# Reordered tensor-engine output-projection start in the last attention head, and reordered softmax steps on the vector engine in the other heads

A Trainium2 kernel in raw Bass, reviewed for correctness before it was run.

## The reference

~~~python
import math
import jax, jax.numpy as jnp
from jax import lax
import numpy as np
D_MODEL = 2048
BATCH = 1
SEQ = 1024
DEPTH = 1
MIX_WIDTH = D_MODEL
LRU_WIDTH = MIX_WIDTH // 2
LRU_BLOCKS = 8
LRU_BLOCK_DIM = LRU_WIDTH // LRU_BLOCKS
CONV_WIDTH = 4
LRU_C = 8.0
ATT_WIDTH = MIX_WIDTH - LRU_WIDTH
ATT_HEADS = 8
HEAD_DIM = ATT_WIDTH // ATT_HEADS
KV_LATENT = 256
IDX_HEADS = 16
IDX_DIM = 64
INDEX_TOPK = 256
Q_BLOCK = 128
REL_BUCKETS = 32
REL_MAX_DIST = 128
EPS = 1e-6
IN_SIZES = (
    LRU_WIDTH,
    LRU_WIDTH,
    ATT_HEADS * HEAD_DIM,
    KV_LATENT,
    ATT_WIDTH,
    IDX_HEADS * IDX_DIM,
    IDX_DIM,
    IDX_HEADS,
)
IN_COLS = sum(IN_SIZES)
IN_SPLITS = tuple(int(v) for v in np.cumsum(IN_SIZES)[:-1])
kernel_name = "hymba_rglru_dsa_hybrid"
def _rmsnorm(x, g):
    x32 = x.astype(jnp.float32)
    y = x32 * lax.rsqrt(jnp.mean(x32 * x32, axis=-1, keepdims=True) + EPS)
    return (y * g.astype(jnp.float32)).astype(x.dtype)
def _layernorm(x, g, b):
    x32 = x.astype(jnp.float32)
    mu = jnp.mean(x32, axis=-1, keepdims=True)
    var = jnp.mean(jnp.square(x32 - mu), axis=-1, keepdims=True)
    y = (x32 - mu) * lax.rsqrt(var + EPS)
    return (y * g.astype(jnp.float32) + b.astype(jnp.float32)).astype(x.dtype)
def _t5_bucket(dist):
    n = jnp.maximum(dist, 0)
    max_exact = REL_BUCKETS // 2
    nf = jnp.maximum(n, 1).astype(jnp.float32)
    large = max_exact + (jnp.log(nf / max_exact) / math.log(REL_MAX_DIST / max_exact)
                         * (REL_BUCKETS - max_exact)).astype(jnp.int32)
    large = jnp.minimum(large, REL_BUCKETS - 1)
    return jnp.where(n < max_exact, n, large)
def _lru_combine(left, right):
    a1, b1 = left
    a2, b2 = right
    return a1 * a2, a2 * b1 + b2
def _rglru_branch(xa, conv_w, conv_b, wa, ba, wx, bx, lam):
    B, S, W = xa.shape
    xp = jnp.pad(xa, ((0, 0), (CONV_WIDTH - 1, 0), (0, 0)))
    xc = conv_b + sum(xp[:, j:j + S] * conv_w[j] for j in range(CONV_WIDTH))
    xb = xc.reshape(B, S, LRU_BLOCKS, LRU_BLOCK_DIM)
    r = jax.nn.sigmoid(jnp.einsum('bsgi,gij->bsgj', xb, wa).reshape(B, S, W) + ba)
    i = jax.nn.sigmoid(jnp.einsum('bsgi,gij->bsgj', xb, wx).reshape(B, S, W) + bx)
    log_a = -LRU_C * r.astype(jnp.float32) * jax.nn.softplus(-lam.astype(jnp.float32))
    a = jnp.exp(log_a)
    mult = jnp.sqrt(-jnp.expm1(2.0 * log_a))
    mult = jnp.where((jnp.arange(S) == 0)[None, :, None], 1.0, mult)
    bvals = mult * (i * xc).astype(jnp.float32)
    _, h = lax.associative_scan(_lru_combine, (a, bvals), axis=1)
    return h.astype(xa.dtype)
def _dsa_branch(q, ckv, qi, ki, wi, ckv_norm_g, ik_g, ik_b, w_uk, w_uv, rel_bias):
    B, S, _ = q.shape
    topk = min(INDEX_TOPK, S // 4)
    nblk = S // Q_BLOCK
    neg = jnp.finfo(jnp.float32).min
    q = q.reshape(B, S, ATT_HEADS, HEAD_DIM)
    q_abs = jnp.einsum('bshd,hdc->bshc', q, w_uk)
    c = _rmsnorm(ckv, ckv_norm_g)
    qi = qi.reshape(B, S, IDX_HEADS, IDX_DIM)
    ki = _layernorm(ki, ik_g, ik_b)
    wi = wi * (IDX_HEADS ** -0.5 * IDX_DIM ** -0.5)
    pos = jnp.arange(S, dtype=jnp.int32)
    def to_blocks(t):
        return jnp.moveaxis(t.reshape((B, nblk, Q_BLOCK) + t.shape[2:]), 1, 0)
    def block_fn(args):
        qa_b, qi_b, wi_b, pos_b = args
        s_idx = jnp.einsum('bqhd,bsd->bqhs', qi_b, ki).astype(jnp.float32)
        score = jnp.einsum('bqhs,bqh->bqs', jax.nn.relu(s_idx), wi_b.astype(jnp.float32))
        causal = pos[None, None, :] <= pos_b[None, :, None]
        score = jnp.where(causal, score, neg)
        _, sel = lax.top_k(score, topk)
        c_sel = jax.vmap(lambda cb, ib: cb[ib])(c, sel)
        logits = jnp.einsum('bqhc,bqkc->bqhk', qa_b, c_sel).astype(jnp.float32) * (HEAD_DIM ** -0.5)
        dist = pos_b[None, :, None] - sel
        bias = rel_bias[_t5_bucket(dist)].astype(jnp.float32)
        logits = logits + jnp.moveaxis(bias, -1, 2)
        logits = jnp.where((dist >= 0)[:, :, None, :], logits, neg)
        p = jax.nn.softmax(logits, axis=-1).astype(c.dtype)
        return jnp.einsum('bqhk,bqkc->bqhc', p, c_sel)
    o = lax.map(block_fn, (to_blocks(q_abs), to_blocks(qi), to_blocks(wi), pos.reshape(nblk, Q_BLOCK)))
    o = jnp.moveaxis(o, 0, 1).reshape(B, S, ATT_HEADS, KV_LATENT)
    out = jnp.einsum('bshc,hcd->bshd', o, w_uv)
    return out.reshape(B, S, ATT_WIDTH)
def setup_inputs(seed: int = 0) -> dict:
    key = jax.random.key(seed)
    ks = jax.random.split(key, 20)
    f32 = jnp.float32
    nrm = lambda k, shape, scale: jax.random.normal(k, shape, f32) * scale
    a0 = jax.random.uniform(ks[9], (DEPTH, LRU_WIDTH), f32, 0.9, 0.999)
    s0 = a0 ** (1.0 / LRU_C)
    lam = jnp.log(s0) - jnp.log1p(-s0)
    return {
        "x": nrm(ks[0], (BATCH, SEQ, D_MODEL), 1.0),
        "norm_g": 1.0 + nrm(ks[1], (DEPTH, D_MODEL), 0.02),
        "w_in": nrm(ks[2], (DEPTH, D_MODEL, IN_COLS), D_MODEL ** -0.5),
        "conv_w": nrm(ks[3], (DEPTH, CONV_WIDTH, LRU_WIDTH), CONV_WIDTH ** -0.5),
        "conv_b": nrm(ks[4], (DEPTH, LRU_WIDTH), 0.01),
        "lru_wa": nrm(ks[5], (DEPTH, LRU_BLOCKS, LRU_BLOCK_DIM, LRU_BLOCK_DIM), LRU_BLOCK_DIM ** -0.5),
        "lru_ba": nrm(ks[6], (DEPTH, LRU_WIDTH), 0.01),
        "lru_wx": nrm(ks[7], (DEPTH, LRU_BLOCKS, LRU_BLOCK_DIM, LRU_BLOCK_DIM), LRU_BLOCK_DIM ** -0.5),
        "lru_bx": nrm(ks[8], (DEPTH, LRU_WIDTH), 0.01),
        "lru_lambda": lam,
        "ckv_norm_g": 1.0 + nrm(ks[10], (DEPTH, KV_LATENT), 0.02),
        "idx_k_norm_g": 1.0 + nrm(ks[11], (DEPTH, IDX_DIM), 0.02),
        "idx_k_norm_b": nrm(ks[12], (DEPTH, IDX_DIM), 0.01),
        "w_uk": nrm(ks[13], (DEPTH, ATT_HEADS, HEAD_DIM, KV_LATENT), HEAD_DIM ** -0.5),
        "w_uv": nrm(ks[14], (DEPTH, ATT_HEADS, KV_LATENT, HEAD_DIM), KV_LATENT ** -0.5),
        "w_out": nrm(ks[15], (DEPTH, MIX_WIDTH, D_MODEL), MIX_WIDTH ** -0.5),
        "rel_bias": nrm(ks[16], (REL_BUCKETS, ATT_HEADS), 0.5),
        "final_norm_g": 1.0 + nrm(ks[17], (D_MODEL,), 0.02),
    }
def reference(x, norm_g, w_in, conv_w, conv_b, lru_wa, lru_ba, lru_wx, lru_bx, lru_lambda,
              ckv_norm_g, idx_k_norm_g, idx_k_norm_b, w_uk, w_uv, w_out, rel_bias, final_norm_g):
    for l in range(DEPTH):
        h = _rmsnorm(x, norm_g[l])
        proj = jnp.einsum('bsd,de->bse', h, w_in[l])
        xa, ga, q, ckv, gb, qi, ki, wi = jnp.split(proj, IN_SPLITS, axis=-1)
        ya = _rglru_branch(xa, conv_w[l], conv_b[l], lru_wa[l], lru_ba[l],
                           lru_wx[l], lru_bx[l], lru_lambda[l]) * jax.nn.silu(ga)
        yb = _dsa_branch(q, ckv, qi, ki, wi, ckv_norm_g[l], idx_k_norm_g[l], idx_k_norm_b[l],
                         w_uk[l], w_uv[l], rel_bias) * jax.nn.silu(gb)
        y = jnp.concatenate([ya, yb], axis=-1)
        x = x + jnp.einsum('bse,ed->bsd', y, w_out[l])
    return _rmsnorm(x, final_norm_g)
_drawn_inputs = setup_inputs
def setup_inputs(seed=0):
    import zlib
    import numpy as np
    out = dict(_drawn_inputs(seed))
    spreads = {}
    factors = {'norm_g': 4.841,
     'conv_b': 10.77,
     'lru_ba': 64.0,
     'lru_bx': 64.0,
     'ckv_norm_g': 8.0,
     'idx_k_norm_g': 8.0,
     'idx_k_norm_b': 8.0,
     'final_norm_g': 8.002}
    for name, (base, spread) in spreads.items():
        noise = np.random.default_rng([zlib.crc32(name.encode()), seed]).standard_normal(out[name].shape)
        drawn = base * np.exp(spread * noise) if base else spread * noise
        out[name] = __import__('jax').numpy.asarray(drawn.astype(out[name].dtype))
    for name, factor in factors.items():
        out[name] = (out[name] * factor).astype(out[name].dtype)
    return out
~~~

## The kernel before

This version passed the check below.

Parts that the change does not touch are left out, as marked.

~~~python
import math
from contextlib import ExitStack
import concourse.bass as bass
from concourse import mybir
F32 = mybir.dt.float32
F32R = mybir.dt.float32r
BF16 = mybir.dt.bfloat16
ALU = mybir.AluOpType
ACT = mybir.ActivationFunctionType
AX = mybir.AxisListType
ds = bass.ds
P = 128
D = 2048
S = 1024
KT = D // P
QB = S // P
LRU = 1024
G = LRU // P
CONV = 4
NH = 8
HD = 128
PAIRS = NH // 2
C = 256
CT = C // P
IH = 16
ID = 64
TOPK = 256
BUCKETS = 32
MAX_DIST = 128
EPS = 1e-6
NT = 512
COL_XA, COL_GA, COL_Q, COL_CKV, COL_GB, COL_QI, COL_KI = 0, 1024, 2048, 3072, 3328, 4352, 5376
KW = ID + IH
PIECES = 4
PK = KT // PIECES
T_KW, T_C, T_QI, T_LRU, T_ATT = 0, 1, 3, 11, 27
TILES = 43
PARS = (CONV + 4) * G + CT + 2
XB = 4
WARM = 36
AHEAD = 3
FIRST_SCORED = TOPK // P
UNITS = 2 * (QB - FIRST_SCORED)
SKIP = FIRST_SCORED * P
IXN = (S - SKIP) // 2
ALL_TOKENS = [(0, 0, NT), (NT, NT, NT)]
IX_TOKENS = [(0, SKIP, IXN), (NT, SKIP + IXN, IXN)]
FULL = sum((q + 1) * P for q in range(QB))
OFF = [P * q * (q + 1) // 2 for q in range(QB)]
SCORED = FULL - OFF[FIRST_SCORED]
NEG = -3.0e38
TAKEN = -3.38e38
BIG = 1.0e30
ROUNDS = TOPK // 8
BR = 3 * P
COPIES = P // NH
OC = 512
OCH = D // OC
OPK = 2
OP = KT // OPK
HALF_T = 4
CHUNKS = 2 * OCH
EARLY = [(0, 0), (0, 1)]
# ... lines 64 to 80 left out
def layer(nc, a, out):
    x, w_in, w_out = a["x"][0], a["w_in"][0], a["w_out"][0]
    yh_d = nc.dram_tensor("y_hi_dram", [G, P, S], F32).ap()
    yl_d = nc.dram_tensor("y_lo_dram", [G, P, S], F32).ap()
    qh_d = nc.dram_tensor("q_hi_dram", [NH, P, S], F32).ap()
    ql_d = nc.dram_tensor("q_lo_dram", [NH, P, S], F32).ap()
    gate_d = nc.dram_tensor("gate_dram", [NH, P, S], F32).ap()
    c_d = nc.dram_tensor("c_dram", [CT, P, S], F32).ap()
    wkh_d = nc.dram_tensor("wuk_hi_dram", [NH, P, CT, HD], F32).ap()
    wkl_d = nc.dram_tensor("wuk_lo_dram", [NH, P, CT, HD], F32).ap()
    wvh_d = nc.dram_tensor("wuv_hi_dram", [PAIRS, P, CT, 2, HD], F32).ap()
    wvl_d = nc.dram_tensor("wuv_lo_dram", [PAIRS, P, CT, 2, HD], F32).ap()
    bias_h = nc.dram_tensor("bias_rows", [NH, P * BR], F32)
    bias_d = bias_h.ap()
    ctx = ExitStack()
    with ctx:
        def sem(name):
            return ctx.enter_context(nc.semaphore(name))
        def alloc(stack):
            return lambda name, shape, dt=F32: stack.enter_context(nc.sbuf_tensor(name, shape, dt))
# ... lines 101 to 284 left out
        PS = [ctx.enter_context(nc.psum_tensor(f"ps{i}", [P, S], F32)) for i in range(4)]
        PJ, X = PS[0:2], PS[2:4]
        PROB_AT = [15 * P, 16 * P, 18 * P, 8 * P, 0, 15 * P, 8 * P, 0]
        prob = [prob_sb[:, PROB_AT[q]:PROB_AT[q] + (q + 1) * P] for q in range(QB)]
        LG = [PS[0][:, 0:NT], PS[0][:, NT:S], PS[1][:, 0:NT], PS[1][:, NT:S], PS[2][:, P:6 * P], PS[0], PS[1], PS[2]]
        LAST = [3, 4, 4, 5, 5, 4, 3, 3]
# ... lines 291 to 442 left out
        def _(sp):
# ... lines 444 to 579 left out
            def head_loads(h):
# ... lines 581 to 586 left out
                tb_load(h + 1)
                if h % 2 == 0 and h < NH - 2:
                    sp.wait_ge(v_mm_s, 2 * h + 4)
                    wv_loads(h // 2 + 1)
# ... lines 591 to 647 left out
        def _(pool):
# ... lines 649 to 706 left out
            def gate_loads(h, last=False):
                for r in range(4):
                    if last and r == 1:
                        low_out(0, [0])
                    pool.wait_ge(o_used, 4 * h + r + 3)
# ... lines 712 to 726 left out
        def _(act):
# ... lines 728 to 929 left out
            def act_head(h):
                last = h == NH - 1
                for q in range(QB):
                    p_copy(h, q)
                    if last and q == 3:
                        act.wait_ge(ro_mm, 4 * (NH - 2) + 4)
                        out_high(0, [0])
                    if q == 3 and not last:
                        copy_v(2 * h + 3, X[1][:, NT:S])
                    if q + 1 == QB and not last:
                        softexp(h + 1, 0)
                        softexp(h + 1, 1)
                    elif q + 2 < QB and q not in (2, 5):
                        softexp(h, q + 2)
                    if q == (2 if last else 1):
                        softexp(h, 4)
                    if q == 0 and not last:
                        copy_v(2 * h + 2, X[1][:, 0:NT])
                    if q == 5:
# ... lines 949 to 1005 left out
        def _(pe):
# ... lines 1007 to 1034 left out
            def keys_tokens(at, n, turned=None):
                for kt in range(KT):
                    if turned and kt == KT // 2:
                        turn_x(turned)
                    if kt % PK == 0:
# ... lines 1040 to 1045 left out
            def project_tile(t, par, turn, between=None, parts=ALL_TOKENS, js=range(PIECES), last_part=True):
                pe.wait_ge(pj_free[par], turn + 1)
                for j in js:
                    pe.wait_ge(w_lo_s, 4 * t + j + 1 + PIECES)
                    for k in range(PK):
                        kt = j * PK + k
                        for at, tok, n in parts:
                            last = triple(PJ[par][:, at:at + n], j, k, slice(tok, tok + n))
                        if k == PK - 1 and last_part:
                            last.then_inc(w_used, 1)
                        if between:
# ... lines 1057 to 1063 left out
            for i in range(1, QB):
                if i > 2 and i + 1 < QB:
                    turn_x(i + 1)
                if i in (1, 3):
# ... lines 1068 to 1109 left out
            def score(t, par, turn, ms, first=False):
                for m in ms:
                    q = FIRST_SCORED + m % (UNITS // 2)
                    k = t * UNITS + (m - UNITS * T_QI)
                    if m == 0:
                        pe.wait_ge(pj_free[par], turn + 2)
                    if m == 0 and first:
                        pe.wait_ge(ki_done, 2)
                        pe.wait_ge(w_nat_s, 1)
                    if m == 1 and first:
                        pe.wait_ge(c_sd, 1)
                    pe.wait_ge(ix_relu, k + 1)
# ... lines 1122 to 1132 left out
                    t - 1, 1 - par, before, range(kt - 3, kt - 2) if 3 <= kt < UNITS + 3 else [], first), parts=parts)
            step_b(T_QI + 1, 0, 2, first=True)
            with pe.Fori(0, 3) as i:
                step_b(i * 2 + (T_QI + 2), 1, i + 2)
                step_b(i * 2 + (T_QI + 3), 0, i + 3)
            step_b(T_LRU, 1, T_LRU // 2, parts=ALL_TOKENS)
            def lru(g, first=False):
                if not first:
                    project_tile(g * 2 + T_LRU, 1, g + T_LRU // 2)
                project_tile(g * 2 + (T_LRU + 1), 0, g + (T_LRU + 1) // 2)
                pe.wait_ge(gates_lo_s, g + 1)
                pe.wait_ge(i_sig, g + 1)
                for k in range(2):
                    for n in range(2):
                        o, tok = X[k][:, n * NT:(n + 1) * NT], slice(n * NT, (n + 1) * NT)
                        nc.tensor.matmul(o, wg_lo[:, k, :], xc_hi[:, tok], start=True, stop=False)
                        nc.tensor.matmul(o, wg_hi[:, k, :], xc_lo[:, tok], start=False, stop=False)
                        last = nc.tensor.matmul(o, wg_hi[:, k, :], xc_hi[:, tok], start=False, stop=True)
                last.then_inc(gates_mm, 1)
            lru(0, first=True)
            with pe.Fori(1, G) as g:
                lru(g)
            project_tile(T_ATT, 1, T_ATT // 2)
            project_tile(T_ATT + 1, 0, (T_ATT + 1) // 2)
            pe.wait_ge(wuk_in, 16)
            pe.wait_ge(i_sig, G + 1)
            for k in range(2):
                for n in range(8):
                    h, t = (8 * k + n) // CT, n % CT
                    last = nc.tensor.transpose(X[k][:, n * P:(n + 1) * P], wuk[:, h, t * P:(t + 1) * P], ident[:, :])
                last.then_inc(wuk_tp, 1)
            with pe.Fori(1, NH) as h:
                project_tile(h * 2 + T_ATT, 1, h + T_ATT // 2)
                project_tile(h * 2 + (T_ATT + 1), 0, h + (T_ATT + 1) // 2)
            def keys(o, k):
                for t in range(CT):
                    hi, lo = (hT[:, G - CT + t, k * NT:(k + 1) * NT] for hT in (hT_hi, hT_lo))
                    nc.tensor.matmul(o, wk_lo[:, t, :], hi, start=(t == 0), stop=False)
                    nc.tensor.matmul(o, wk_hi[:, t, :], lo, start=False, stop=False)
                    last = nc.tensor.matmul(o, wk_hi[:, t, :], hi, start=False, stop=(t == CT - 1))
                return last
            def keys_half(h, k):
                pe.wait_ge(wk_ld, 32 * h + 32)
                if h > 0:
                    pe.wait_ge(o_used, 4 * h + 1 + k)
                keys(X[1][:, k * NT:(k + 1) * NT], k).then_inc(k_mm_s, 1)
            def values(quarter, bank, halves=range(2)):
                i, n = quarter // 4, quarter % 4
                pe.wait_ge(wv_ld, 32 * i + 32)
                for s in halves:
                    tok = slice((2 * n + s) * P, (2 * n + s + 1) * P)
                    o = bank[:, s * 2 * HD:(s + 1) * 2 * HD]
                    for t in range(CT):
                        hi, lo = (hT[:, G - CT + t, tok] for hT in (hT_hi, hT_lo))
                        whi, wlo = (w[:, t, :, :].rearrange("p o d -> p (o d)") for w in (wv_hi, wv_lo))
                        nc.tensor.matmul(o, lo, whi, start=(t == 0), stop=False)
                        nc.tensor.matmul(o, hi, wlo, start=False, stop=False)
                        last = nc.tensor.matmul(o, hi, whi, start=False, stop=(t == CT - 1))
                if halves[-1] == 1:
                    last.then_inc(v_mm_s, 1)
            def logits(h, q):
                if q % 4 == 0:
                    pe.wait_ge(q_ld[q // 4], 32 * h + 32)
                    pe.wait_ge(k_lo_s, 2 * h + q // 4 + 1)
                pe.wait_ge(p_cp, 8 * h + q + 5 - LAST[q])
                tok = slice(q * P, (q + 1) * P)
                for n, e in pieces(q):
                    nc.tensor.matmul(LG[q][:, n:e], q_lo[:, tok], k_hi[:, n:e], start=True, stop=False)
                    nc.tensor.matmul(LG[q][:, n:e], q_hi[:, tok], k_lo[:, n:e], start=False, stop=False)
                    last = nc.tensor.matmul(LG[q][:, n:e], q_hi[:, tok], k_hi[:, n:e], start=False, stop=True)
                last.then_inc(lg_mm, 1)
            def turn_p(h, q):
                pe.wait_ge(p_norm, 8 * h + q + 1)
                for t in range(q + 1):
                    last = nc.tensor.transpose(LG[q][:, t * P:(t + 1) * P], prob[q][:, t * P:(t + 1) * P],
                                               ident[:, :])
                last.then_inc(p_tp, 1)
            def read_out(h, pr, ts=None):
                ts = ts or range(2 * pr + 2)
                if ts[0] == 0:
                    pe.wait_ge(p_cp, 8 * h + 2 * pr + 6)
                    pe.wait_ge(v_cp, 4 * (h // 2) + pr + 1)
                    if pr < 2 and h < NH - 1:
                        pe.wait_ge(v_cp, 2 * h + pr + 3)
                    elif pr >= 2 and h < NH - 1:
                        pe.wait_ge(k_lo_s, 2 * h + pr + 1)
                    else:
                        pe.wait_ge(o_used, 4 * h + pr + 3)
                k = pr % 2
                for t in ts:
                    c0 = P if t == 2 * pr + 1 else 0
                    last = nc.tensor.matmul(X[1][:, k * NT + c0:k * NT + 2 * P], vP[(h // 2) % 2][:, t, h % 2, :],
                                            pT[k][:, t, c0:2 * P], start=(t == 0), stop=(t == 2 * pr + 1))
                if ts[-1] == 2 * pr + 1:
                    last.then_inc(ro_mm, 1)
            def banks(u, q):
                return PS[2 * u + q // 2][:, (q % 2) * NT:(q % 2) * NT + OC]
            def out_rows(th, u, j, q):
                tok = slice((th * HALF_T + q) * P, (th * HALF_T + q + 1) * P)
                for k in range(OPK):
                    kt = j * OPK + k
                    o, whi, wlo = banks(u, q), wo_hi[j % 2][:, k, :], wo_lo[j % 2][:, k, :]
                    nc.tensor.matmul(o, hT_lo[:, kt, tok], whi, start=(kt == 0), stop=False)
                    nc.tensor.matmul(o, hT_hi[:, kt, tok], wlo, start=False, stop=False)
                    last = nc.tensor.matmul(o, hT_hi[:, kt, tok], whi, start=False, stop=(kt == KT - 1))
                return last
            def out_early(j, q):
                pe.wait_ge(y_ld, 32 * (G - CT))
                pe.wait_ge(wo_lo_s, j + 5)
                out_rows(0, 0, j, q)
            def pe_head(h):
                last = h == NH - 1
                for q in range(QB):
                    if q > 0:
                        turn_p(h, q)
                    if q in (3, 4, 6):
                        read_out(h, {3: 0, 4: 1, 6: 2}[q])
                    if q == 3 and not last:
                        values(2 * h + 3, X[1][:, NT:S], [1])
                    if 0 < q < QB - AHEAD:
                        logits(h, q + AHEAD)
                        if last and q == 1:
                            read_out(h - 1, 3, range(4, 8))
                    elif q > 5 and not last:
                        logits(h + 1, 2 * q - 12)
                        logits(h + 1, 2 * q - 11)
                    if q < 2 and not last and (h > 0 or q > 0):
                        if h > 0:
                            pe.wait_ge(o_used, 4 * h + q + 3)
                        values(2 * h + q + 2, X[1][:, q * NT:(q + 1) * NT], range(2 - q))
                    if q == 5 and not last:
                        keys_half(h + 1, 0)
                        keys_half(h + 1, 1)
                    if last and q > 5:
                        out_early(0, q - 6)
                read_out(h, 3, range(4) if h == NH - 2 else None)
                if not last:
                    turn_p(h + 1, 0)
            pe.wait_ge(c_lo_s, 1)
            pe.wait_ge(wuk_lo_s, 2)
            keys_half(0, 0)
            keys_half(0, 1)
            for n in range(2):
                values(n, X[0][:, n * NT:(n + 1) * NT])
            pe.wait_ge(pj_free[0], TILES // 2 + 2)
            pe.wait_ge(pj_free[1], TILES // 2 + 1)
            for q in range(4):
                logits(0, q)
            values(2, X[1][:, 0:NT])
            turn_p(0, 0)
            for h in range(NH):
                pe_head(h)
            def out_chunk(cg, th, u, step=1, first=False):
                for j in range(OP):
                    if first and j == HALF_T - 1:
                        pe.wait_ge(y_ld_end, 32 * CT)
                    if first and j == HALF_T:
                        pe.wait_ge(y_att, 4 * NH + 1)
                    pe.wait_ge(wo_lo_s, 8 * cg + step * j + 5)
                    for q in range(HALF_T):
                        if j == 0:
                            pe.wait_ge(o_add, 4 * cg + q + 1)
                        if first and (j, q) in EARLY:
                            continue
                        last = out_rows(th, u, j, q)
                        if j == OP - 1 and q < HALF_T - 1:
                            last.then_inc(o_mm, 1)
                    last.then_inc(wo_used, 1)
            out_chunk(0, 0, 0, first=True)
            out_chunk(1, 0, 1)
            out_chunk(2, 0, 0)
            out_chunk(3, 0, 1)
            out_chunk(CHUNKS - 4, 1, 0)
            out_chunk(CHUNKS - 3, 1, 1)
            out_chunk(CHUNKS - 2, 1, 0, step=2)
            for q in range(HALF_T):
                pe.wait_ge(o_add, 4 * (CHUNKS - 1) + q + 1)
                for kt in range(KT):
                    if q == 0 and kt % OPK == 0:
                        pe.wait_ge(wo_lo_s, OP * (CHUNKS - 2) + 2 * (kt // OPK) + 6)
                    tok = slice((HALF_T + q) * P, (HALF_T + q + 1) * P)
                    whi, wlo = hT_hi[:, kt, 0:OC], hT_lo[:, kt, 0:OC]
                    o = banks(1, q)
                    nc.tensor.matmul(o, hT_lo[:, kt, tok], whi, start=(kt == 0), stop=False)
                    nc.tensor.matmul(o, hT_hi[:, kt, tok], wlo, start=False, stop=False)
                    last = nc.tensor.matmul(o, hT_hi[:, kt, tok], whi, start=False, stop=(kt == KT - 1))
                last.then_inc(o_mm, 1)
        @block.vector
        def _(dve):
            nc.vector.sem_inc(ix_acc, 8)
            nc.vector.sem_inc(y_lru, 1)
            nc.vector.sem_inc(o_used, 4)
            nc.vector.sem_inc(y_att, 1)
            nc.vector.sem_inc(o_add, 8)
            step = Tally(dve_step)
            tt, stt = nc.vector.tensor_tensor, nc.vector.scalar_tensor_tensor
            def chain(ins):
                dve.wait_ge(dve_step, step.did(ins))
            def hold():
                nc.vector.memset(pause[:, :], 0.0)
            nc.vector.memset(eps[:, :], EPS).then_inc(eps_made, 1)
            nc.vector.memset(par_rows[:, :], 0.0).then_inc(rows_clear, 1)
            dve.wait_ge(g_tp, 1)
            nc.vector.tensor_copy(g_col[:, :], X[0][:, 0:KT]).then_inc(g_made, 1)
            def norm_x(i):
                dve.wait_ge(x_sd, i + 1)
                root, inverse = (stat[:, k * XB + i % XB:k * XB + i % XB + 1] for k in (1, 2))
                chain(nc.vector.reciprocal(inverse, root))
                nc.vector.tensor_scalar(xin[:, i % XB, :], xin[:, i % XB, :], inverse, None, ALU.mult
                                        ).then_inc(x_norm, 1)
            def low_x(i):
                for j in range(2):
                    dve.wait_ge(h_hi, 2 * i + j + 1)
                    part = (slice(None), slice(8 * j, 8 * j + 8), slice(i * P, (i + 1) * P))
                    tt(hT_lo[part], X[j][:, :].rearrange("p (t s) -> p t s", s=P),
                       hT_hi[part].bitcast(F32), ALU.subtract).then_inc(h_lo, 1)
            norm_x(0)
            for i in range(QB):
                if i + 1 < QB:
                    norm_x(i + 1)
                if i == 0:
                    dve.wait_ge(bias_in, 32)
                    nc.vector.tensor_copy(rel_wide[:, :, :], rel[:, :].rearrange("b (h o) -> b h o", o=1).broadcast_to(
                        [BUCKETS, NH, COPIES])).then_inc(rel_made, 1)
                if i == 3:
                    dve.wait_ge(bias_mm, 1)
                    nc.vector.tensor_copy(bias_sb[:, :], PJ[1][:, 0:BR]).then_inc(bias_cp, 1)
                low_x(i)
            dve.wait_ge(x_tp, 2 * QB)
            dve.wait_ge(rel_made, 1)
            chain(nc.vector.memset(ones_k[:, :].bitcast(F32), 1.0 / ID))
            nc.vector.memset(ones_c[:, :].bitcast(F32), 1.0 / C).then_inc(ones_made, 1)
            chain(nc.vector.memset(scores[:, :], 0.0))
            dve.wait_ge(consts, 1)
            for q in range(FIRST_SCORED, QB):
                s = step.did(nc.vector.tensor_copy(scores[:, off(q) + q * P:off(q) + (q + 1) * P], causal[:, :]))
            dve.wait_ge(dve_step, s)
            dve.wait_ge(small_cp, 1)
            lam = lru_p[:, 3, :]
            chain(nc.vector.tensor_scalar(sp_t[:, 4, :], lam, -1.0, None, ALU.mult))
            chain(nc.vector.tensor_scalar(sp_t[:, 2, :], sp_t[:, 4, :], 0.0, None, ALU.max))
            tt(sp_t[:, 0, :], sp_t[:, 4, :], lam, ALU.min).then_inc(sp_in, 1)
            dve.wait_ge(ks_hi_s, 1)
            dve.wait_ge(pj_free[0], 2)
            tt(ks[ID:P, :], kw_sb[0:ID, :], ks[0:ID, :].bitcast(F32), ALU.subtract).then_inc(ks_lo_s, 1)
            dve.wait_ge(k_mean, 1)
            tt(kw_sb[0:ID, :], kw_sb[0:ID, :], X[0][0:ID, :], ALU.subtract).then_inc(k_dev, 1)
            dve.wait_ge(k_dev, 1)
            chain(tt(c_sq1[0:ID, :], kw_sb[0:ID, :], kw_sb[0:ID, :], ALU.mult))
            dve.wait_ge(k_sq, 1)
# ... lines 1383 to 1424 left out
            def add_scores(t, first=False):
                for m in range(UNITS):
                    if first and m == 0:
                        latent_scaled(2)
                    if first and m == 2:
                        latent_inverse(3)
                    if first and m == 6:
                        latent_scaled(3)
                    q = FIRST_SCORED + m % (UNITS // 2)
# ... lines 1434 to 1461 left out
                    hold()
                    for q in range(FIRST_SCORED, QB):
                        left = scores[:, off(q):off(q) + (q + 1) * P]
                        marked = step.did(nc.vector.match_replace(left, top8[:, q, :], left, TAKEN))
                    dve.wait_ge(dve_step, marked)
                    hold()
            per = ROUNDS // (G + NH)
            with dve.Fori(0, G) as g:
                step.enter(g, 2 + 12 * per + 4)
                dve.wait_ge(xc0, g + 1)
                xa = PJ[1]
                for n in (1, 2, 3):
                    tap = stt(xc[:, n:], xa[:, 0:S - n], conv_w[:, CONV - 1 - n, ds(g, 1)], xc[:, n:],
                              ALU.mult, ALU.add)
                    if n < 3:
                        chain(tap)
                    else:
                        tap.then_inc(pj_free[1], 1)
                dve.wait_ge(wg_hi_s, g + 1)
                tt(wg_lo[:, :, :], w_gates[:, :, :], wg_hi[:, :, :].bitcast(F32), ALU.subtract)
                dve.wait_ge(xc_hi_s, g + 1)
                tt(xc_lo[:, :], xc[:, :], xc_hi[:, :].bitcast(F32), ALU.subtract).then_inc(gates_lo_s, 1)
                top_rounds(per)
                dve.wait_ge(a_sq, g + 1)
                stt(th[:, :], rg[:, :], 1.0, th[:, :], ALU.add, ALU.mult).then_inc(one_m, 1)
                dve.wait_ge(i_sig, g + 2)
                chain(tt(ig[:, :], ig[:, :], xc[:, :], ALU.mult))
                dve.wait_ge(g_sig, g + 1)
                tt(sg[:, :], PJ[0][:, :], sg[:, :], ALU.mult).then_inc(pj_free[0], 1)
                dve.wait_ge(root, g + 1)
                chain(nc.vector.memset(th[:, 0:1], 1.0))
                chain(tt(ig[:, :], ig[:, :], th[:, :], ALU.mult))
                chain(nc.vector.tensor_tensor_scan(rg[:, :], av[:, :], ig[:, :], 0.0, ALU.mult, ALU.add))
                tt(sg[:, :], sg[:, :], rg[:, :], ALU.mult).then_inc(y_lru, 1)
                step.leave(G)
            dve.wait_ge(y_lru, G + 1)
            def finish_gate(h):
                dve.wait_ge(d_sig, h + 1)
                tt(ig[:, :], PJ[0][:, :], ig[:, :], ALU.mult).then_inc(pj_free[0], 1)
            def low_q(h):
                dve.wait_ge(q_hi_s, h + 1)
                dve.wait_ge(q_lo_st, h * 16 + 16)
                stt(q_out_lo[:, :], PJ[1][:, :], -HD ** -0.5, q_out_hi[:, :].bitcast(F32), ALU.mult, ALU.subtract
                    ).then_inc(pj_free[1], 1)
            dve.wait_ge(y_hi_st, 16 * (G + 1))
            dve.wait_ge(y_lo_s, G)
            for h in range(2):
                if h == 0:
                    low_q(h)
                top_rounds(per)
                if h == 1:
                    low_q(h)
                finish_gate(h)
                if h == 0:
                    for k in range(2):
                        dve.wait_ge(wuk_hi_s, k + 1)
                        tt(wuk_lo[k][:, :, :], X[k][:, :].rearrange("p (t d) -> p t d", d=HD),
                           wuk_hi[k][:, :, :].bitcast(F32), ALU.subtract).then_inc(wuk_lo_s, 1)
                else:
                    dve.wait_ge(wuv_hi_s, 1)
                    tt(wuv_lo[:, :, :, :, :], wuv[:, :, :, :, :], wuv_hi[:, :, :, :, :].bitcast(F32), ALU.subtract
                       ).then_inc(wuv_lo_s, 1)
            with dve.Fori(2, NH - 1) as h:
                step.enter(h - 2, 12 * per)
                top_rounds(per)
                low_q(h)
                finish_gate(h)
                step.leave(NH - 3)
            top_rounds(per)
            low_q(NH - 1)
            dve.wait_ge(wuv_st, 32)
            for q in range(FIRST_SCORED, QB):
                nc.vector.tensor_scalar(mask[:, OFF[q]:OFF[q] + (q + 1) * P], scores[:, off(q):off(q) + (q + 1) * P],
                                        (NEG + TAKEN) / 2, BIG, ALU.is_gt, ALU.mult)
            nc.vector.memset(mask[:, P:2 * P], 0.0)
            nc.vector.tensor_scalar(mask[:, 0:P], causal[:, :], NEG / 2, BIG, ALU.is_lt, ALU.mult)
            nc.vector.tensor_scalar(mask[:, 2 * P:3 * P], causal[:, :], NEG / 2, BIG, ALU.is_lt, ALU.mult
                                    ).then_inc(mask_s, 1)
            dve.wait_ge(mask_s, 1)
            finish_gate(NH - 1)
            def low_k(h, k):
                dve.wait_ge(k_hi_s, 2 * h + k + 1)
                part = slice(k * NT, (k + 1) * NT)
                tt(k_lo[:, part], X[1][:, part], k_hi[:, part].bitcast(F32), ALU.subtract).then_inc(k_lo_s, 1)
            def softmin(h, q):
                w = (q + 1) * P
                n = min(w, 2 * P)
                p = h % 2
                if q == 0:
                    dve.wait_ge(tb_ld[p], 16 * (h // 2) + 16)
                dve.wait_ge(lg_mm, 8 * h + q + 1)
                lg = LG[q]
                chain(tt(lg[:, w - n:w], lg[:, w - n:w], tb[p][:, 2 * P - n:2 * P], ALU.add))
                dve.wait_ge(p_tp, 8 * h + q + 1)
                hold()
                nc.vector.tensor_tensor_reduce(prob[q], lg[:, 0:w], mask[:, OFF[q]:OFF[q] + w],
                                               1.0, 3.0e38, ALU.add, ALU.min, sums[:, q, 0:1]
                                               ).then_inc(lg_used, 1)
            def normalise(h, q):
                dve.wait_ge(p_exp, 8 * h + q + 1)
                chain(nc.vector.reciprocal(sums[:, q, 2:3], sums[:, q, 1:2]))
                nc.vector.tensor_scalar(prob[q], prob[q], sums[:, q, 2:3], None, ALU.mult).then_inc(p_norm, 1)
            def gated(h, r):
                dve.wait_ge(ro_mm, 4 * h + r + 5)
                dve.wait_ge(gate_ld[r % 2], h * 32 + 16 * (r // 2) + 16)
                dve.wait_ge(y_att, 4 * h + r + 1)
                tt(yf[:, :], X[1][:, (r % 2) * NT:(r % 2) * NT + 2 * P], gate[:, r % 2, :], ALU.mult).then_inc(o_used, 1)
            def cut_y(h, r):
                tok = slice(2 * r * P, 2 * (r + 1) * P)
                dve.wait_ge(o_used, 4 * h + r + 5)
                y3 = yf[:, :].rearrange("p (o s) -> p o s", o=1)
                chain(nc.vector.tensor_copy(hT_hi[:, ds(h + G, 1), tok], y3))
                tt(hT_lo[:, ds(h + G, 1), tok], y3, hT_hi[:, ds(h + G, 1), tok].bitcast(F32), ALU.subtract
                   ).then_inc(y_att, 1)
            def dve_head(h):
                for q in range(3):
                    softmin(h, q + AHEAD)
                    normalise(h, q + 2)
                softmin(h, 6)
                gated(h, 0)
                normalise(h, 5)
                cut_y(h, 0)
                normalise(h, 6)
                gated(h, 1)
                softmin(h, 7)
                low_k(h + 1, 0)
                cut_y(h, 1)
                normalise(h, 7)
                low_k(h + 1, 1)
                softmin(h + 1, 0)
                softmin(h + 1, 1)
                normalise(h + 1, 0)
                if h == NH - 2:
                    normalise(h + 1, 1)
                gated(h, 2)
                softmin(h + 1, 2)
                if h < NH - 2:
                    normalise(h + 1, 1)
                    cut_y(h, 2)
                    gated(h, 3)
                    cut_y(h, 3)
            def dve_last(h):
                softmin(h, 3)
                normalise(h, 2)
                softmin(h, 4)
                normalise(h, 3)
                cut_y(h - 1, 2)
                softmin(h, 5)
                normalise(h, 4)
                gated(h - 1, 3)
                softmin(h, 6)
                normalise(h, 5)
                normalise(h, 6)
                cut_y(h - 1, 3)
                gated(h, 0)
                softmin(h, 7)
                cut_y(h, 0)
                gated(h, 1)
                normalise(h, 7)
                cut_y(h, 1)
                for r in (2, 3):
                    gated(h, r)
                    cut_y(h, r)
            low_k(0, 0)
            low_k(0, 1)
            softmin(0, 0)
            softmin(0, 1)
            softmin(0, 2)
            normalise(0, 0)
            normalise(0, 1)
            for h in range(NH - 1):
                dve_head(h)
            dve_last(NH - 1)
            dve.wait_ge(y_att, 4 * NH + 1)
            def add_residual(cg, c, u, half=None):
                for q in range(HALF_T):
                    if q < HALF_T - 1 or half == 1:
                        dve.wait_ge(o_mm, cg * (HALF_T - 1) + q + 1)
                    else:
                        dve.wait_ge(wo_used, cg * OP + OP + 2)
                    r = res[q][:, ds(c * OC, OC)]
                    tt(r, PS[2 * u + q // 2][:, (q % 2) * NT:(q % 2) * NT + OC], r, ALU.add).then_inc(o_add, 1)
                    if half == 1:
                        final_norm(cg, q, 1)
                if half == 0:
                    final_norm(cg, 0, HALF_T)
            def final_norm(cg, q, n):
                dve.wait_ge(o_sq, 4 * cg + q + n + 1)
                nc.vector.reduce_sum(fstat[:, 0, q:q + n], ssq[:, q:q + n, :], AX.X).then_inc(f_tot, 1)
                dve.wait_ge(f_sd, 1 if n > 1 else q + 2)
                chain(nc.vector.reciprocal(fstat[:, 2, q:q + n], fstat[:, 1, q:q + n]))
                for k in range(q, q + n):
                    for part, g in ((slice(0, D // 2), gf0), (slice(D // 2, D), gf1)):
                        stt(res[k][:, part], res[k][:, part], fstat[:, 2, k:k + 1], g[:, :],
                            ALU.mult, ALU.mult).then_inc(f_out, 1)
            dve.wait_ge(gf_in, 32)
            for half in range(2):
                dve.wait_ge(res_in, 64 * (half + 1))
                with dve.Fori(0, OCH // 2 - 1) as i:
                    for u in range(2):
                        add_residual(i * 2 + (OCH * half + u), i * 2 + u, u)
                add_residual(OCH * half + OCH - 2, OCH - 2, 0)
                add_residual(OCH * half + OCH - 1, OCH - 1, 1, half)
def distance_buckets():
    import numpy as np
    dist = np.maximum(2 * P - 1 - np.arange(BR), 0)
    exact = BUCKETS // 2
    far = exact + (np.log(np.maximum(dist, 1) / exact) / math.log(MAX_DIST / exact)
                   * (BUCKETS - exact)).astype(np.int64)
    bucket = np.where(dist < exact, dist, np.minimum(far, BUCKETS - 1))
    hot = (np.arange(BUCKETS)[:, None] == bucket[None, :]).astype(np.float32)
    hot[BUCKETS - 1] -= 1.0
    return np.ascontiguousarray(-hot)
_INS = ["x", "norm_g", "w_in", "conv_w", "conv_b", "lru_wa", "lru_ba", "lru_wx", "lru_bx", "lru_lambda",
        "ckv_norm_g", "idx_k_norm_g", "idx_k_norm_b", "w_uk", "w_uv", "w_out", "rel_bias", "final_norm_g"]
def kernel(**inputs):
    import numpy as np
    import concourse.bacc as bacc
    from concourse.bass_utils import run_bass_kernel_spmd
    nc = bacc.Bacc("TRN2", target_bir_lowering=False, num_devices=1)
    arrays, aps = {}, {}
    values = {name: np.ascontiguousarray(inputs[name]) for name in _INS}
    values["onehot"] = distance_buckets()
    for name, v in values.items():
        arrays[f"in_{name}"] = v
        aps[name] = nc.dram_tensor(f"in_{name}", v.shape, mybir.dt.from_np(v.dtype), kind="ExternalInput").ap()
    out = nc.dram_tensor("out_0", (1, S, D), F32, kind="ExternalOutput").ap()
    layer(nc, aps, out)
    r = run_bass_kernel_spmd(nc, [arrays], core_ids=[0])
    return r.results[0]["out_0"]
~~~

## The change

The change fills idle time in the attention phase. In the last head the tensor engine starts the first early output-projection product right after the transposes of query block 6, ahead of the third read-out, so that it works while that read-out's operand is being prepared. In the other heads the vector engine normalises block 3 before it takes the row minima of blocks 4 and 5, so that the transposes of block 3 become ready sooner. No arithmetic is altered.

~~~diff
--- before.py
+++ after.py
@@ -1244,8 +1244,10 @@
                 last = h == NH - 1
                 for q in range(QB):
                     if q > 0:
                         turn_p(h, q)
+                    if last and q == 6:
+                        out_early(0, 0)
                     if q in (3, 4, 6):
                         read_out(h, {3: 0, 4: 1, 6: 2}[q])
                     if q == 3 and not last:
                         values(2 * h + 3, X[1][:, NT:S], [1])
@@ -1262,10 +1264,10 @@
                         values(2 * h + q + 2, X[1][:, q * NT:(q + 1) * NT], range(2 - q))
                     if q == 5 and not last:
                         keys_half(h + 1, 0)
                         keys_half(h + 1, 1)
-                    if last and q > 5:
-                        out_early(0, q - 6)
+                    if last and q == 7:
+                        out_early(0, 1)
                 read_out(h, 3, range(4) if h == NH - 2 else None)
                 if not last:
                     turn_p(h + 1, 0)
             pe.wait_ge(c_lo_s, 1)
@@ -1573,11 +1575,14 @@
                 chain(nc.vector.tensor_copy(hT_hi[:, ds(h + G, 1), tok], y3))
                 tt(hT_lo[:, ds(h + G, 1), tok], y3, hT_hi[:, ds(h + G, 1), tok].bitcast(F32), ALU.subtract
                    ).then_inc(y_att, 1)
             def dve_head(h):
-                for q in range(3):
-                    softmin(h, q + AHEAD)
-                    normalise(h, q + 2)
+                softmin(h, 3)
+                normalise(h, 2)
+                normalise(h, 3)
+                softmin(h, 4)
+                softmin(h, 5)
+                normalise(h, 4)
                 softmin(h, 6)
                 gated(h, 0)
                 normalise(h, 5)
                 cut_y(h, 0)
~~~

## The check

The check is the build for the chip, then a run in the instruction-level simulator with its race detector on. The run must end, and the outputs must be finite and agree with the reference within bounds. The ways it can end:

A. it passes
B. a data race: two accesses to the same memory (SBUF, PSUM or DRAM) that nothing orders, a PSUM bank conflict among them
C. a semaphore race: a wait that different increments can meet, or an increment or clear that is not ordered with a wait and can change what the wait sees
D. deadlock or hang: instructions wait on each other for ever, whether the build finds the cycle, the simulator stops, or the run times out
E. NaN or inf turns up in an output or on the way
F. wrong values: finite, but they differ from the reference by more than the check allows
G. a read of memory that was never written or still holds another tile's data, or an access out of bounds
H. the build refuses the kernel: no space, an operand or instruction that the hardware rules do not allow, or a check of the builder such as low-precision accumulation
I. the chip stops the program with an error

## The review, before the run

**DVE reorder in `dve_head`.** The new order is softmin 3, normalise 2, normalise 3, softmin 4, softmin 5, normalise 4.
- Counters: `lg_used` still rises in the order 3, 4, 5, 6 and `p_norm` in the order 2, 3, 4, so no count changes meaning.
- Deadlock: `normalise(h, 3)` waits for `p_exp >= 8h+4`, which is `softexp(h, 3)` at ACT's q=1. Ahead of that, ACT needs `turn_p(h, 1)`, `softexp(h, 2)` and `copy_v(2h+2)`. These need `normalise(h, 1)`, `softmin(h, 2)` and `values(2h+2)`, and none of them needs `softmin(h, 4)`. `softexp(h, 4)` follows `softexp(h, 3)` on ACT. No cycle.
- `prob` overlap: `prob[5]` covers `prob[0..2]`. The waits imply that `p_tp` starts at 3, so `softmin(h, 5)` still follows `turn_p(h, 2)`. `prob[4]` and `prob[3]` are disjoint.
- PSUM: `turn_p(h, 3)` can now precede `softmin(h, 4)`. It writes `LG[3]`, while `softmin(h, 4)` uses `LG[4]`, in `PS[2]`. `turn_p(h, 4)` still waits for `normalise(h, 4)`. Safe.
- `sums` columns are per q, and the `chain` counts are rebuilt in emission order. Safe.

**PE move in `pe_head(NH-1)`.** `out_early(0, 0)` writes `banks(0, 0)`, which is `PS[0][:, 0:512]`. The previous user is `LG[5] = PS[0]`: `turn_p(h, 5)` puts six transposes in columns 0:768, and ACT's `p_copy(h, 5)` reads them into `pT`. The product must therefore follow `p_copy(h, 5)`.

The old code had that order through `read_out(h, 2)`, which came first on PE and waits `pe.wait_ge(p_cp, 8 * h + 2 * pr + 6)`, that is 8h+10. The waits imply that `p_cp` starts at 4, so this means 8h+6 copies, the last being `p_copy(h, 5)`. `logits` confirms the requirement: for q=0 of the next head, `8 * h + q + 5 - LAST[q]` also demands the previous head's copy 5 before `PS[0]` is written again.

The new code calls `out_early(0, 0)` before that wait. The orderings that remain are:
- `turn_p(h, 6)` waits `p_norm >= 8h+7`, so `normalise(h, 6)`, so `softexp(h, 6)`. ACT issues `softexp(h, 6)` at its q=4, before `p_copy(h, 5)` at q=5. It proves nothing about the copy.
- `pe.wait_ge(wo_lo_s, j + 5)` is met by Pool's `low_out(0, [0])`. The matching `out_high(0, [0])` is at ACT's q=3, again before copy 5.
- `y_ld` counts loads of LRU rows. No visible line ties it to copy 5.
- `turn_p(h, 5)` is earlier on PE, but that orders only PE's two writes, not ACT's read.

So after `turn_p(h, 5)` ACT may be reading `PS[0]` while PE, after seven more transposes, starts a `start=True` matmul into its first bank. That is an unordered read and write of the same bytes, and also of one PSUM bank and quadrant by two engines, which the Trainium skill's PSUM page says the hardware does not arbitrate. If the write lands first, probabilities of block 5 are replaced by output partial sums.

**Other checks.**
- `out_early(0, 1)` stays at q=7, after `read_out(h, 2)`, so bank 1 of `PS[0]` is covered.
- Accumulation: after `out_early(0, 0)` nothing else in the last head starts a group in that bank, and `out_chunk` skips the `EARLY` pairs. Safe.
- Liveness: the visible sources of `out_early(0, 0)`'s waits do not need `read_out(h, 2)`.
- Shapes, dtypes and allocations are unchanged.

The place that deserves the least trust is `if last and q == 6: out_early(0, 0)` ahead of `read_out`. Only a hidden wait in `low_out` or the y loads could close it, and the visible call sites suggest none.

Chances: A 8%, B 83%, C 1%, D 3%, E 1%, F 3%, G 1%, H 0%, I 0%.

Forecast: B

## The result

The version failed with a data race.

~~~text
PsumBankConflict: PSUM bank conflict (core 0): Activation READ(ps0) and the earlier PE WRITE(ps0) both use PSUM bank 0, partitions 0-31, and nothing orders them: the earlier instruction is PE instruction #5799 and engine Activation is only synchronized with PE instructions through #5786. Two engines may not access one 2048-byte PSUM bank within the same 32-partition quadrant at the same time, reads included and whether or not their bytes overlap (here partitions 0-127 on PE and 0-127 on Activation): the bank is one single-ported RAM per partition and the hardware does not arbitrate. On trn2 the NEFF runs to completion and NRT reports TRAINIUM_NC_ERROR_TYPE_PSUM_COLLISION (NRT_EXEC_COMPLETED_WITH_ERR, code 1004), a colliding read can return corrupted data and a colliding Activation or DVE write is mostly dropped; measured for every pairing of a PE write, an Activation read or write and a DVE read or write in one block, clean across quadrants and across banks. Order the two with a semaphore wait, or put them on different banks. (neuron-cc's scheduler fences such pairs, in a pass concourse does not run; Tile serializes the accesses to each PSUM bank.)
Prior Instruction I-6306 :  PE Matmult out=[dt.float32@ps0_set:[[1024, 128], [1, 512]]] in=[dt.float32r@wo_hi0_set+512:[[1024, 128], [1, 512]], dt.float32r@hT_hi_set+1024:[[16384, 128], [1, 128]]] start_tensor_calc=False stop_tensor_calc=False tile_size=(128, 128) tile_position=(0, 0) 
Current Instruction I-2424 : ACT Activation wait:S[p_tp]>=65 out=[dt.float32@pT0_set+128:[[1536, 128], [256, 6], [1, 128]]] in=[dt.float32@ps0_set:[[1024, 128], [1, 768]], 0, 1, 0] func=ActivationFunctionType.Copy  update:S[p_cp]++1
~~~

## The repair

A later version passed the same check. Against the failing version:

~~~diff
--- before.py
+++ after.py
@@ -1233,18 +1233,20 @@
                     kt = j * OPK + k
                     o, whi, wlo = banks(u, q), wo_hi[j % 2][:, k, :], wo_lo[j % 2][:, k, :]
                     nc.tensor.matmul(o, hT_lo[:, kt, tok], whi, start=(kt == 0), stop=False)
                     nc.tensor.matmul(o, hT_hi[:, kt, tok], wlo, start=False, stop=False)
                     last = nc.tensor.matmul(o, hT_hi[:, kt, tok], whi, start=False, stop=(kt == KT - 1))
                 return last
             def out_early(j, q):
                 pe.wait_ge(y_ld, 32 * (G - CT))
                 pe.wait_ge(wo_lo_s, j + 5)
+                if q == 0:
+                    pe.wait_ge(p_cp, 8 * (NH - 1) + 10)
                 out_rows(0, 0, j, q)
             def pe_head(h):
                 last = h == NH - 1
                 for q in range(QB):
                     if q > 0:
                         turn_p(h, q)
                     if last and q == 6:
                         out_early(0, 0)
                     if q in (3, 4, 6):
~~~

## Why

**The fault.** The change puts `out_early(0, 0)` directly after `turn_p(h, 6)` in the last head, ahead of `read_out(h, 2)`. Its matmuls write `banks(0, 0)`, which is `PS[0][:, 0:512]`. That bank can still hold the first four of the six transposed blocks of block 5's probabilities: `LG[5]` is `PS[0]`, `turn_p(7, 5)` fills columns 0:768, and ACT's `p_copy(7, 5)` must read them out first.

**What was lost.** Before the change, PE passed `pe.wait_ge(p_cp, 8 * h + 2 * pr + 6)` in `read_out(7, 2)` first. With h=7 and pr=2 this is 66. The visible waits imply that `p_cp` starts at 4, so 66 means 62 copies, the 62nd being `p_copy(7, 5)`. That wait served the read-out's own operand `pT`, and it also protected `PS[0]`. The early product moved in front of it.

The remaining waits do not replace it. `turn_p(7, 6)` needs `normalise(7, 6)`, hence `softexp(7, 6)`, which ACT issues at its q=4, before `p_copy(7, 5)`. The run shows that `y_ld` and `wo_lo_s` do not supply the order either.

**The message counted out.**
- The ACT reader waits `p_tp>=65` and reads 768 columns, six blocks, into `pT0`. The visible waits imply that `p_tp` starts at 3, and `turn_p(7, 5)` is the 62nd, giving 65. The reader is `p_copy(7, 5)`.
- The PE writer takes `hT_hi_set+1024` and `wo_hi0_set+512`, with start and stop false. This is kt=1, k=1, the high-by-high product and the last of the six matmuls in `out_rows(0, 0, 0, 0)`.
- ACT is synchronised with PE only through #5786, and the writer is #5799, 13 later. Between `turn_p(7, 5)` and the writer the last head issues seven transposes of `turn_p(7, 6)` and six matmuls, which is 13 if waits are not numbered. So #5786 fits the last transpose of `turn_p(7, 5)`.

The tool lists the write as the earlier instruction. The copy therefore came after its source columns 0:512 had been overwritten in that run's order.

**The repair.** It adds `if q == 0:` and `pe.wait_ge(p_cp, 8 * (NH - 1) + 10)` to `out_early`. The threshold is 66, the same as in `read_out(7, 2)`. The message shows `update:S[p_cp]++1` on the reading activation itself, so the count rises when the read completes. PE then cannot write the bank before the copy is done. This is a real ordering on the instructions that clashed, so it cures the fault.

`out_early(0, 1)` needs no such line. It runs at q=7, after `read_out(7, 2)` has passed the same wait. The move can still pay: `out_early(0, 0)` no longer stands behind the `o_used` wait of `read_out(7, 2)`.

**Unrelated lines.** The reorder in `dve_head` applies to heads 0 to 6 only, while head 7 runs `dve_last`. The repair leaves it untouched and the later version passed.

**Not settled.** The run stopped at the conflict, so no output error was measured. The bodies of `p_copy`, `low_out` and the y loads are left out above. The initial values of `p_cp` and `p_tp` are inferred from the waits, though 65 agrees with the inference.

## On a chip

Yes, it can do harm: if the matmuls land before the copy, block 5's probabilities in columns 0:512 are replaced by projection partial sums, and if the two overlap in time the bank collides. The collision rests on the PSUM page of the Trainium skill, which says such a pair is not arbitrated, ends with status 1004 and mostly returns wrong data to the reader; the overwrite follows from the code. Which of the two happens on a chip, or neither if the copy finishes first, depends on timing and was not run.

## The review in hindsight

The review was right in letter and place. The deciding step was to ask who last used `PS[0]` and what had ordered the product after that use: "The old code had that order through `read_out(h, 2)`, which came first on PE". It then went through the waits left between `turn_p(h, 5)` and the moved product and found that `softexp(h, 6)` is issued before `p_copy(h, 5)`.

Its inferred start of 3 for `p_tp` and its "seven more transposes" both agree with the message (`p_tp>=65`, and 13 instructions from #5786 to #5799). The one open point, a hidden wait in `low_out` or the y loads, was stated as open and given a small chance; the run closed it. The DVE reorder, cleared by counting, stayed in the version that passed.

## What to carry to other kernels

When a block of instructions moves ahead of another on one engine, list the waits it used to stand behind and what each protected. A wait written for one operand may also be the only guard of a PSUM bank that the moved code writes.
A wait on a later step of a pipeline by itself proves nothing about a copy that the other engine issues after that step, so read the other engine's issue order.
Put the missing wait on a semaphore that the reading instruction itself increments, and check its count and that nothing it waits for needs the instructions behind it.
